# A change to a kernel

A Trainium2 kernel in Tile. Each change is traced through the code before it is run; then its result is given, and at the end why.

## The inputs

From the reference program:

~~~python
D_MODEL = 1024
BATCH = 1
SEQ = 128
DEPTH = 2
DEC_BATCH = 1
DEC_SEQ = 512
PAST_LEN = 128
GRID_W = 64
HEAD_DIM = 64
N_EVEN = (DEPTH + 1) // 2
N_ODD = DEPTH // 2
H_A = 8
Q_RANK = 256
KV_RANK = 128
NOPE_A = 64
ROPE_A = 32
V_A = 64
QK_A = NOPE_A + ROPE_A
H_B = 8
NA_ROWS = 8
NA_COLS = 16
H_C = 8
KV_C = 2
H_D = 8
KV_D = 2
SWA_HALF = 128
QBLOCK = 128
ROPE_THETA = 10000.0
EPS = 1e-6
NEG_INF = -1e30
EVEN_SPLITS = (Q_RANK, KV_RANK, ROPE_A, H_A * V_A, H_B * HEAD_DIM, H_B * HEAD_DIM, H_B * HEAD_DIM, H_B * HEAD_DIM)
EVEN_IN = sum(EVEN_SPLITS)
EVEN_MIX = H_A * V_A + H_B * HEAD_DIM
ODD_SPLITS = (H_C * HEAD_DIM, KV_C * HEAD_DIM, KV_C * HEAD_DIM, H_C * HEAD_DIM, H_D * HEAD_DIM, KV_D * HEAD_DIM, KV_D * HEAD_DIM, H_D * HEAD_DIM)
ODD_IN = sum(ODD_SPLITS)
ODD_MIX = H_C * HEAD_DIM + H_D * HEAD_DIM
kernel_name = 'hybrid_diffusion_prefix_trunk_step'
~~~

The reference program's inputs, by name, type and shape:

~~~text
x_prompt: float32 [1, 128, 1024]
x_sample: float32 [1, 512, 1024]
cache_mla_ckv: float32 [1, 1, 128, 128]
cache_mla_krope: float32 [1, 1, 128, 32]
cache_na_k: float32 [1, 1, 8, 128, 64]
cache_na_v: float32 [1, 1, 8, 128, 64]
cache_gqa_k: float32 [1, 1, 2, 128, 64]
cache_gqa_v: float32 [1, 1, 2, 128, 64]
cache_swa_k: float32 [1, 1, 2, 128, 64]
cache_swa_v: float32 [1, 1, 2, 128, 64]
c: float32 [1, 1024]
c_ctx: float32 [1024]
norm_g: float32 [2, 1024]
w_mod: float32 [2, 1024, 3072]
b_mod: float32 [2, 3072]
w_in_even: float32 [1, 1024, 2976]
mla_qa_g: float32 [1, 256]
w_q_up: float32 [1, 256, 768]
mla_kva_g: float32 [1, 128]
w_kv_up: float32 [1, 128, 1024]
mla_q_g: float32 [1, 96]
mla_k_g: float32 [1, 96]
na_q_g: float32 [1, 64]
na_k_g: float32 [1, 64]
na_rpb: float32 [1, 8, 15, 31]
w_out_even: float32 [1, 1024, 1024]
w_in_odd: float32 [1, 1024, 2560]
gqa_q_g: float32 [1, 64]
gqa_k_g: float32 [1, 64]
swa_q_g: float32 [1, 64]
swa_k_g: float32 [1, 64]
swa_sink: float32 [1, 8]
w_out_odd: float32 [1, 1024, 1024]
~~~

## The kernel

This version passes the check below. Parts that the changes do not touch are left out, as marked.

~~~python
from contextlib import ExitStack
import numpy as np
import concourse.bass as bass
import concourse.tile as tile
from concourse import mybir
from concourse._compat import with_exitstack
F32 = mybir.dt.float32
F32R = mybir.dt.float32r
AF = mybir.ActivationFunctionType
OP = mybir.AluOpType
AX = mybir.AxisListType
PSUM = bass.MemoryType.PSUM
DRAM = bass.MemoryType.DRAM
# ... lines 14 to 19 stand in the diff
R_QA, R_KVA, R_NAK, R_MQ, R_MK = 0, 256, 384, 512, 576
R_GQ, R_GK, R_SQ, R_SK, R_SINK, N_ROWS = 640, 768, 896, 1024, 1152, 1160
@with_exitstack
def trunk_kernel(ctx: ExitStack, tc: tile.TileContext, a: dict):
    nc = tc.nc
    V, S, G, T = nc.vector, nc.scalar, nc.gpsimd, nc.tensor
    dma = nc.sync.dma_start
    def pool(name, side="left", bufs=1, space=None):
        kw = dict(name=name, bufs=bufs, reuse_waits="tile")
        if space is not None:
            kw["space"] = space
        else:
            kw["side"] = side
        return tc.alloc_tile_pool(**kw)
    psum = pool("psum", space=PSUM)
    def ps_s():
        return psum.tile([128, 2, 512], F32, tag="S", name="ps_s", bufs=2)
    def ps_t():
        return psum.tile([128, 512], F32, tag="T", name="ps_t", bufs=4)
    def ps_o():
# ... lines 40 to 45 stand in the diff
    wp = pool("wp")
    ident = const.tile([128, 128], F32, name="ident")
    cols = const.tile([128, N_COLS], F32, name="cols")
    cT = const.tile([128, 8, 2], F32, name="cT")
    sel = const.tile([128, 2], F32, name="sel")
    sc = const.tile([128, 8, 32], F32, name="sc")
    bs1 = const.tile([128, 16], F32, name="bs1")
    modS = const.tile([128, 2, 8, 2], F32, name="modS")
    modB = const.tile([128, 2, 8, 2], F32, name="modB")
    modG = const.tile([128, 2, 8, 2], F32, name="modG")
    gcol = const.tile([128, 4], F32, name="gcol")
    S.preload_act_table_set("natural_log_exp_and_others")
    dma(out=cT, in_=a["cT"])
    dma(out=cols, in_=a["cols"])
    dma(out=ident, in_=a["ident"])
    dma(out=sel, in_=a["sel"])
    V.memset(sc, 0.0)
    ce = const.tile([128, 8, 2], F32, name="ce")
    S.activation(out=ce, in_=cT, func=AF.Exp, scale=-1.0)
    V.tensor_scalar(out=ce, in0=ce, scalar1=1.0, scalar2=None, op0=OP.add)
    V.reciprocal(out=ce, in_=ce)
    V.tensor_tensor(out=sc[:, :, 0:2], in0=cT, in1=ce, op=OP.mult)
    for l in range(2):
        V.tensor_scalar(out=bs1[:, 8 * l:8 * l + 8], in0=cols[:, C_B + 24 * l + 8:C_B + 24 * l + 16],
                        scalar1=1.0, scalar2=None, op0=OP.add)
    V.tensor_scalar(out=gcol[:, 0:1], in0=cols[:, C_NAQ:C_NAQ + 1], scalar1=-(64 ** -0.5), scalar2=None, op0=OP.mult)
    V.tensor_scalar(out=gcol[:, 1:2], in0=cols[:, C_NAK:C_NAK + 1], scalar1=1.0, scalar2=None, op0=OP.mult)
    V.tensor_scalar(out=gcol[:, 2:3], in0=cols[:, C_MQ:C_MQ + 1], scalar1=-(96 ** -0.5), scalar2=None, op0=OP.mult)
    V.tensor_scalar(out=gcol[:, 3:4], in0=cols[:, C_MK:C_MK + 1], scalar1=1.0, scalar2=None, op0=OP.mult)
# ... lines 75 to 77 left out
        S.activation(out=y, in_=x, func=AF.Ln)
        S.activation(out=y, in_=y, func=AF.Exp, scale=-0.5)
        V.scalar_tensor_tensor(out=t, in0=y, scalar=-0.5, in1=y, op0=OP.mult, op1=OP.mult)
        V.tensor_tensor(out=t, in0=t, in1=x, op=OP.mult)
        V.scalar_tensor_tensor(out=y, in0=t, scalar=1.5, in1=y, op0=OP.add, op1=OP.mult)
        return y
    def rstd(p, ss, n, d, nm):
        r = p.tile([128, n], F32, tag="rs" + nm, name="rs", bufs=2)
        V.tensor_scalar(out=r, in0=ss, scalar1=1.0 / d, scalar2=EPS, op0=OP.mult, op1=OP.add)
        return rsqrt(p, r, n, nm)
    def seg(src, off, n, nseg=1, stride=0):
        X = src.shape[1]
        def f(k):
            return bass.AP(tensor=src.tensor, offset=src.offset + k * 128 * X + off,
                           ap=[[X, 128], [stride, nseg], [1, n]])
# ... lines 93 to 95 left out
    for p in range(4):
        chunks["BP%d" % p] = (seg(we, 928 + 128 * p, 128, 4, 512), 4, 128)
    chunks["GA"] = (seg(we, 416, 512), 1, 512)
    chunks["E0"] = (seg(we, 0, 416), 1, 416)
    chunks["C1"] = (seg(wo, 0, 256, 2, 512), 2, 256)
    chunks["GC"] = (seg(wo, 768, 512), 1, 512)
    chunks["C2"] = (seg(wo, 256, 256, 2, 1536), 2, 256)
    chunks["D1"] = (seg(wo, 1280, 512), 1, 512)
    chunks["GD"] = (seg(wo, 2048, 512), 1, 512)
# ... lines 105 to 112 stand in the diff
        i = st["load"]
        if i >= len(pieces):
            return
        st["load"] += 1
        c, k = pieces[i]
        f, ns, n = chunks[c]
        t = wp.tile([128, 512], F32, tag="raw", name="raw", bufs=NRAW)
        dma(out=t[:, 0:ns * n].rearrange("p (s n) -> p s n", s=ns), in_=f(k))
        raws[i] = t
    def split_w(dst_hi, dst_lo, src, i):
        S.activation(out=dst_hi, in_=src, func=AF.Copy)
        (V if i % 2 else G).tensor_tensor(out=dst_lo, in0=src, in1=f32(dst_hi), op=OP.subtract)
    wextra = []
    def wtile():
# ... lines 127 to 132 left out
        return wp.tile([128, 2, 512], F32R, tag="W", name="W", bufs=NW)
    def conv():
        i = st["conv"]
        if i >= len(pieces):
            return
        st["conv"] += 1
        c, k = pieces[i]
        _, ns, n = chunks[c]
        w = ns * n
        t = wtile()
        r = raws.pop(i)
        split_w(t[:, 0, 0:w], t[:, 1, 0:w], r[:, 0:w], i)
        W[c, k] = t
        load_raw()
    PASS = ((0, 0), (0, 1), (1, 0))
    def wmod_load(p, l, c0s, n, bufs):
        t = p.tile([128, 8, len(c0s) * n], F32, tag="wm", name="wm", bufs=bufs)
        src = a["w_mod"]
        for i, c0 in enumerate(c0s):
# ... lines 152 to 160 left out
        S.activation(out=out, in_=ps[:, 0:n], func=AF.Copy)
# ... lines 162 to 164 left out
        V.tensor_scalar(out=modS[:, l, j, :], in0=ps[:, 0:2], scalar1=bs1[:, 8 * l + j:8 * l + j + 1],
                        scalar2=cols[:, C_G + 8 * l + j:C_G + 8 * l + j + 1], op0=OP.add, op1=OP.mult)
        V.tensor_scalar(out=modB[:, l, j, :], in0=ps[:, 2:4], scalar1=cols[:, C_B + 24 * l + j:C_B + 24 * l + j + 1],
                        scalar2=None, op0=OP.add)
# ... lines 169 to 184 left out
    def xrow(x, t, perm):
        if t == 4:
            return a["x_prompt"]
        src = a["x_sample"]
        if perm:
            return bass.AP(tensor=src.tensor, offset=src.offset + 16 * t * D, ap=[[D, 16], [64 * D, 8], [1, D]])
        return src[128 * t:128 * t + 128, :]
    def norm_rows(p, x):
        j = p.tile([128, 1024], F32, tag="junk", name="junk", bufs=1)
        ss = p.tile([128, 1], F32, tag="nss", name="nss", bufs=2)
        S.activation(out=j, in_=x, func=AF.Square, accum_out=ss)
        r = rstd(p, ss, 1, D, "n")
        V.tensor_scalar(out=x, in0=x, scalar1=r, scalar2=None, op0=OP.mult)
    def h_evac(hT, l, j, n0, n, ps, p, v):
        sc_, sh_ = modS[:, l, j, v:v + 1], modB[:, l, j, v:v + 1]
        hi, lo = hT[:, j, 0, n0:n0 + n], hT[:, j, 1, n0:n0 + n]
        S.activation(out=hi, in_=ps, func=AF.Identity, scale=sc_, bias=sh_)
        t = p.tile([128, 512], F32, tag="h32", name="h32", bufs=2)
        V.tensor_scalar(out=t[:, 0:n], in0=ps, scalar1=sc_, scalar2=sh_, op0=OP.mult, op1=OP.add)
        G.tensor_tensor(out=lo, in0=t[:, 0:n], in1=f32(hi), op=OP.subtract)
    def tok_units(hT, t, c, c0, c1, getps, post, last):
        box = {}
        def unit(k0):
            def f():
                if k0 == 0:
                    box["ps"] = getps()
                ps = box["ps"]
                for k in (k0, k0 + 1):
                    for i, (x, y) in enumerate(PASS):
                        T.matmul(ps[:, 0:c1 - c0], lhsT=hT[:, k, x, 128 * t:128 * t + 128],
                                 rhs=W[c, k][:, y, c0:c1], start=(k == 0 and i == 0), stop=(k == 7 and i == 2))
                if last:
                    conv()
                    conv()
                if k0 == 6:
# ... lines 220 to 226 stand in the diff
                if hf == 0 and k0 == 0:
                    box["g"] = dst()
                if k0 == 0:
                    box["ps"] = ps_c()
                ps, g = box["ps"], box["g"]
                for k in (k0, k0 + 1):
                    for i, (x, y) in enumerate(PASS):
                        T.matmul(ps[:, 0:320], lhsT=W[c, k][:, x, c0:c0 + 128],
                                 rhs=hT[:, k, y, 320 * hf:320 * hf + 320],
                                 start=(k == 0 and i == 0), stop=(k == 7 and i == 2))
                if last and hf == 1:
                    conv()
# ... lines 239 to 245 stand in the diff
                    V.tensor_tensor(out=gs, in0=ps[:, 0:320], in1=e, op=OP.mult)
            return f
        return [(6 * 320 / 2.4, unit(hf, k)) for hf in range(2) for k in (0, 2, 4, 6)]
    filler = []
    credit = [0.0]
    def fill(ns):
        credit[0] += ns
        while filler and credit[0] > 0:
            c, f = filler.pop(0)
            f()
            credit[0] -= c
    def drain():
        fill(1e9)
        credit[0] = 0.0
    def emit(units):
        for _, f in units:
            f()
    evn = [0]
    def copy_ps(out, in_):
        evn[0] += 1
        if evn[0] % 2:
            V.tensor_copy(out, in_)
        else:
            S.activation(out=out, in_=in_, func=AF.Copy)
    def softmax_fin(P, den, n, w):
        V.reciprocal(out=den, in_=den)
        G.tensor_tensor(out=P, in0=P, in1=den[:, :, None].to_broadcast([128, n, w]), op=OP.mult)
# ... lines 273 to 279 left out
    def band_pair(p, Q, KH, KL, Vt, nb, sink, y, g, perm, budget, mid=None):
# ... lines 281 to 283 left out
        def scores(j):
# ... lines 285 to 296 left out
            P = p.tile([128, 2, 512], F32, tag="P", name="P", bufs=3)
            m = p.tile([128, 2], F32, tag="m", name="m", bufs=4)
            den = p.tile([128, 2], F32, tag="den", name="den", bufs=4)
            if j < 4:
                n0 = BANDS[j][3]
                for e in range(2):
                    V.tensor_tensor_reduce(out=P[:, e, 0:w], in0=s[:, e, 0:w], in1=nb[e][:, n0:n0 + w], scale=1.0,
                                           scalar=3e38 if sink is None else sink[e][1], op0=OP.add, op1=OP.min,
                                           accum_out=m[:, e:e + 1])
                src = P
            else:
# ... lines 308 to 311 left out
                src = s
            for e in range(2):
                S.activation(out=P[:, e, 0:w], in_=src[:, e, 0:w], func=AF.Exp, scale=-1.0, bias=m[:, e:e + 1],
                             accum_out=den[:, e:e + 1])
# ... lines 316 to 343 left out
        def out():
            o = ps_o()
            parts = (("c", 0, 2, 0), ("c", 11, 2, 256), (0, 1, 2, 0), (1, 2, 3, 0), (2, 6, 3, 128), (3, 10, 2, 256))
# ... lines 347 to 373 left out
    class Full:
        def __init__(self, p, npair, prep, score, Vt, y, gates, perm, budget, glist=None, g0=0):
# ... lines 376 to 381 left out
        def s_step(self, h, t):
# ... lines 383 to 385 left out
            P = p.tile([128, 640], F32, tag="P", name="P", bufs=4)
# ... lines 387 to 389 left out
            S.activation(out=P.rearrange("p (u n) -> p u n", u=2), in_=s[:, :, 0:320], func=AF.Exp, scale=-1.0, bias=m,
                         accum_out=den)
# ... lines 392 to 394 left out
        def p_step(self, i):
# ... lines 396 to 399 left out
            P = p.tile([128, 2, 128], F32, tag="Pp", name="Pp", bufs=1)
# ... lines 401 to 403 left out
            for e in range(2):
                S.activation(out=P[:, e, :], in_=s[:, e, 0:128], func=AF.Exp, scale=-1.0, bias=m[:, e:e + 1],
                             accum_out=den[:, e:e + 1])
            softmax_fin(P, den, 2, 128)
            self.Pp[i] = P
        def t_step(self, h, t):
# ... lines 410 to 413 left out
            P = self.P[h, t]
# ... lines 415 to 423 left out
        def pt_step(self, i):
            p = self.p
            P = self.Pp.pop(i)
# ... lines 427 to 443 left out
        def run(self):
            steps = []
            for i in range(self.npair):
                steps += [(2 * i, t) for t in range(4)] + [("p", i)] + [(2 * i + 1, t) for t in range(4)]
            LAG = 2
            self.prep(0)
            self.prep(1)
            for n in range(len(steps) + LAG):
                if n < len(steps):
                    x = steps[n]
                    if x[0] == "p":
                        self.p_step(x[1])
                    else:
                        self.s_step(*x)
                        if x[1] == 0 and 0 < x[0] < 2 * self.npair - 1:
                            self.prep(x[0] + 1)
                fill(self.budget)
                if n >= LAG:
                    x = steps[n - LAG]
                    if x[0] == "p":
                        self.pt_step(x[1])
                    else:
                        self.t_step(*x)
                        if x[0] % 2 and x[1] == 3:
                            fill(self.budget)
                            self.out(x[0] // 2)
    def hi_lo(p, hi, lo, src, gain=None):
# ... lines 471 to 476 left out
    def acopy(out, in_, gain=None):
        if gain is None:
            S.activation(out=out, in_=in_, func=AF.Copy)
        else:
            S.activation(out=out, in_=in_, func=AF.Copy, scale=gain)
    def lo_of(out, src, hi, gain=None):
# ... lines 483 to 492 left out
    def k_dup(K, e, dst, src, gain=None):
        a0, a1 = 64 * e, 64 * e + 64
        gn = None if gain is None else gain[a0:a1]
        for h0 in (0, 64):
            acopy(dst(K[h0:h0 + 64]), src[a0:a1], gn)
    def transposes(ps, srcs):
        for i, s in enumerate(srcs):
            w = s.shape[1]
            T.transpose(ps[0:w, 128 * i:128 * i + 128], s, ident)
    y0 = pool("y0", side="right")
    hp = pool("hT0", side="right")
# ... lines 504 to 512 stand in the diff
        gB.append(bp.tile([128, 640], F32, tag="gB", name="gB", bufs=2))
        return gB[-1]
    def new_gA():
        gA.append(ga.tile([128, 640], F32, tag="gA", name="gA", bufs=4))
        return gA[-1]
    sp = pool("start")
# ... lines 519 to 525 left out
        dma(out=x, in_=xrow(None, t, True))
# ... lines 527 to 549 left out
    def start_proj(j):
        for i, (x, y) in enumerate(PASS):
            for t in range(5):
                T.matmul(accs[t][:, 0:384], lhsT=hT[:, j, x, 128 * t:128 * t + 128], rhs=W["BP0", j][:, y, 0:384],
                         start=(j == 0 and i == 0), stop=(j == 7 and i == 2), skip_group_check=True)
    for j in range(8):
        ms = start_mod(j)
        start_h(j, ms)
        conv()
        if j + 3 < 8:
            start_load(j + 3)
        if j > 0:
            start_proj(j - 1)
    start_proj(7)
# ... lines 564 to 569 stand in the diff
    maskB = bp.tile([128, 896], F32, name="maskB")
    nakrow = bp.tile([128, 128], F32, name="nakrow")
    rows = a["rows"]
    def brow(t, r0, n):
        dma(out=t, in_=bass.AP(tensor=rows.tensor, offset=rows.offset + r0, ap=[[0, 128], [1, n]]))
    dma(out=naK, in_=a["nakT"])
    dma(out=naV, in_=a["nav"])
    dma(out=maskB, in_=a["maskB"])
    brow(nakrow, R_NAK, 128)
# ... lines 579 to 582 left out
    def b_post(p):
        def f(t, ps):
            S.activation(out=vv[p][:, t, :], in_=ps[:, 256:384], func=AF.Copy)
            q = qk[p][:, t, :]
            V.tensor_copy(q, ps[:, 0:256])
            sq = bp.tile([128, 256], F32, tag="sq", name="sq", bufs=2)
            S.activation(out=sq, in_=q, func=AF.Square)
            ss = bp.tile([128, 4], F32, tag="ss", name="ss", bufs=2)
            V.tensor_reduce(out=ss, in_=sq.rearrange("p (h d) -> p h d", h=4), axis=AX.X, op=OP.add)
            r = rstd(bp, ss, 4, 64, "b")
            qv = q.rearrange("p (h d) -> p h d", h=4)
            G.tensor_tensor(out=qv, in0=qv, in1=r[:, :, None].to_broadcast([128, 4, 64]), op=OP.mult)
            if t == 4:
                kn = bp.tile([128, 128], F32, tag="kn", name="kn", bufs=1)
                G.tensor_tensor(out=kn, in0=q[:, 128:256], in1=nakrow, op=OP.mult)
                dma(out=a["new_na_k"][2 * p:2 * p + 2].rearrange("h t d -> t h d"),
                    in_=kn.rearrange("t (h d) -> t h d", h=2))
                dma(out=a["new_na_v"][2 * p:2 * p + 2].rearrange("h t d -> t h d"),
                    in_=vv[p][:, 4, :].rearrange("t (h d) -> t h d", h=2))
        return f
    def b_prep(p):
        gq, gk = gcol[:, 0:1], gcol[:, 1:2]
        Q, KH = [], []
        for e in range(2):
            Q.append(bp.tile([128, 640], F32R, tag="Q", name="Q", bufs=2))
            KH.append(bp.tile([128, 896], F32R, tag="KH", name="KH", bufs=2))
        KL = bp.tile([128, 896], F32R, tag="KL", name="KL", bufs=1)
# ... lines 610 to 629 left out
    def b_bias(p):
        nb = []
        for e in range(2):
            r = bp.tile([128, 384], F32, tag="rpb", name="rpb", bufs=2)
            dma(out=r, in_=a["rpbT"][2 * p + e])
            t = bp.tile([128, 1152], F32, tag="nb", name="nb", bufs=2)
            G.memset(t[:, 256:384], 0.0)
            G.memset(t[:, 768:896], 0.0)
            G.tensor_tensor(out=t[:, 0:256], in0=maskB[:, 0:256], in1=r[:, 0:256], op=OP.subtract)
            G.tensor_tensor(out=t[:, 384:768], in0=maskB[:, 256:640], in1=r, op=OP.subtract)
# ... lines 640 to 666 stand in the diff
    Av = at.tile([128, 6, 8, 64], F32, name="Av")
    ep = pool("ep")
    wq = ep.tile([128, 2, 2, 768], F32R, name="wq")
# ... lines 670 to 703 stand in the diff
        j = ep.tile([128, 32], F32, tag="kj", name="kj", bufs=2)
        S.activation(out=j, in_=kr[:, t, :], func=AF.Square, accum_out=krs[:, t:t + 1])
        V.tensor_scalar(out=krs[:, t:t + 1], in0=krs[:, t:t + 1], scalar1=96 * EPS, scalar2=None, op0=OP.add)
        rot = ep.tile([128, 32], F32, tag="rot", name="rot", bufs=2)
        tt = min(t, 4)
        V.tensor_tensor(out=rot, in0=kr[:, t, :], in1=tabs[:, 2, tt, :], op=OP.mult)
        if t < 4:
            m2 = ep.tile([128, 32], F32, tag="m2", name="m2", bufs=2)
            V.tensor_tensor(out=m2[:, 0:16], in0=kr[:, t, 16:32], in1=tabs[:, 3, tt, 0:16], op=OP.mult)
            V.tensor_tensor(out=m2[:, 16:32], in0=kr[:, t, 0:16], in1=tabs[:, 3, tt, 16:32], op=OP.mult)
            V.tensor_tensor(out=rot, in0=rot, in1=m2, op=OP.add)
        return rot
    def e_kv(t, lhs):
        ps = ps_s()
        for u in range(2):
            for i, (x, y) in enumerate(PASS):
                T.matmul(ps[:, u, :], lhsT=lhs(x), rhs=wkv[:, y, 512 * u:512 * u + 512], start=(i == 0), stop=(i == 2))
        rot = e_rope_k(t)
        pv = ps.rearrange("p u (h x) -> p (u h) x", x=128)
        S.activation(out=Av[:, t], in_=pv[:, :, 64:128], func=AF.Copy)
        sq = ep.tile([128, 8, 96], F32, tag="esq", name="esq", bufs=1)
        S.activation(out=sq[:, :, 0:64], in_=pv[:, :, 0:64], func=AF.Square)
        ss = ep.tile([128, 8], F32, tag="ess", name="ess", bufs=2)
        V.tensor_reduce(out=ss, in_=sq[:, :, 0:64], axis=AX.X, op=OP.add)
        V.tensor_scalar(out=ss, in0=ss, scalar1=krs[:, t:t + 1], scalar2=1.0 / 96, op0=OP.add, op1=OP.mult)
        r = rsqrt(ep, ss, 8, "k")
        rb = r[:, :, None]
        V.tensor_tensor(out=Ak[:, t, :, 0:64], in0=pv[:, :, 0:64], in1=rb.to_broadcast([128, 8, 64]), op=OP.mult)
        G.tensor_tensor(out=Ak[:, t, :, 64:96], in0=rot[:, None, :].to_broadcast([128, 8, 32]),
                        in1=rb.to_broadcast([128, 8, 32]), op=OP.mult)
    def e_q(t, LT):
        ps = ps_s()
# ... lines 736 to 742 left out
        sq = ep.tile([128, 8, 96], F32, tag="esq", name="esq", bufs=1)
        pq = ps[:, :, 0:384]
        S.activation(out=sq.rearrange("p (u h) d -> p u (h d)", u=2), in_=pq, func=AF.Square)
        ss = ep.tile([128, 8], F32, tag="ess", name="ess", bufs=2)
        V.tensor_reduce(out=ss, in_=sq, axis=AX.X, op=OP.add)
        r = rstd(ep, ss, 8, 96, "q")
        for u in range(2):
            V.tensor_tensor(out=Aq[:, t, 4 * u:4 * u + 4, :], in0=ps[:, u, 0:384].rearrange("p (h d) -> p h d", h=4),
                            in1=r[:, 4 * u:4 * u + 4, None].to_broadcast([128, 4, 96]), op=OP.mult)
        x = Aq[:, t, :, 64:96]
        cg = tabs[:, 0, t, None, :].to_broadcast([128, 8, 32])
        if t == 4:
            G.tensor_tensor(out=x, in0=x, in1=cg, op=OP.mult)
            return
        m1 = ep.tile([128, 8, 32], F32, tag="qm1", name="qm1", bufs=1)
        m2 = ep.tile([128, 8, 32], F32, tag="qm2", name="qm2", bufs=1)
        G.tensor_tensor(out=m1, in0=x, in1=cg, op=OP.mult)
        for i in range(2):
# ... lines 761 to 783 stand in the diff
        transposes(ps, [l[:, 128 * i:128 * i + 128] for i in range(3)])
        LT = ep.tile([128, 2, 384], F32R, tag="LT", name="LT", bufs=1)
# ... lines 786 to 805 stand in the diff
            box = {}
            def ld(i=i, box=box):
                if what == "gate":
                    box["wm"] = wmod_load(p, l, (2048 + 256 * i,), 256, 2)
                else:
                    box["wm"] = wmod_load(p, l, (1024 + 128 * i, 128 * i), 128, 2)
            def mv(i=i, box=box):
                ms = p.tile([128, 256], F32, tag="ms", name="ms", bufs=1)
                matvec(box["wm"], 256, ms, ps_c())
                (mod_G if what == "gate" else mod_T)(l, i, ms, ps_c())
# ... lines 816 to 821 left out
        def f(i=i, mv=mv):
            mv()
            if i + 2 < len(mods):
                mods[i + 2][0]()
# ... lines 826 to 828 left out
    def a_prep(h):
# ... lines 830 to 841 left out
    def a_score(h, t, s):
        t_ = AK[h]
        if t == 4:
            for i, (x, y) in enumerate(PASS):
                T.matmul(s, lhsT=t_[x][:, 1280:1408], rhs=t_[y][:, 640:768], start=(i == 0), stop=(i == 2))
            return
        for i, (x, y) in enumerate(PASS):
# ... lines 849 to 872 stand in the diff
        for t in range(5):
            if t < 4:
# ... lines 875 to 894 stand in the diff
    at.release()
    ga.release()
    hp = pool("hT1")
# ... lines 898 to 907 stand in the diff
        ss = op.tile([128, 1], F32, tag="nss", name="nss", bufs=2)
        S.activation(out=xn, in_=x, func=AF.Square, accum_out=ss)
        r = rstd(op, ss, 1, D, "n")
        V.tensor_scalar(out=xn, in0=x, scalar1=r, scalar2=None, op0=OP.mult)
        pend.append((t, xn))
    def l1_h():
        t, xn = pend.pop(0)
        v = int(t == 4)
        for q in range(2):
            ps = ps_t()
            for i in range(4):
                j = 4 * q + i
                T.transpose(ps[:, 128 * i:128 * i + 128], xn[:, 128 * j:128 * j + 128], ident)
            for i in range(4):
                h_evac(hT1, 1, 4 * q + i, 128 * t, 128, ps[:, 128 * i:128 * i + 128], op, v)
    pend = []
    def l1_done(t, x):
# ... lines 925 to 934 stand in the diff
    yCt = y1.tile([128, 4, 640], F32, name="yCt")
    ropeO = cp.tile([128, 2, 5, 64], F32, name="ropeO")
    orow = cp.tile([128, 520], F32, name="orow")
    nsink = cp.tile([128, 8], F32, name="nsink")
    qscale = cp.tile([128, 1], F32, name="qscale")
    ctxk = cp.tile([128, 2, 128], F32, name="ctxk")
    ctxv = cp.tile([128, 2, 128], F32, name="ctxv")
    kvC = cp.tile([128, 5, 256], F32, name="kvC")
    kvD = cp.tile([128, 5, 256], F32, name="kvD")
    dma(out=ropeO, in_=a["ropeO"])
    brow(orow, R_GQ, 520)
    dma(out=ctxk[:, 0, :], in_=a["gkT"])
    dma(out=ctxk[:, 1, :], in_=a["skT"])
    dma(out=ctxv[:, 0, :], in_=a["gv"])
    dma(out=ctxv[:, 1, :], in_=a["sv"])
    V.tensor_scalar(out=nsink, in0=orow[:, 512:520], scalar1=-1.0, scalar2=None, op0=OP.mult)
    V.memset(qscale, -(64 ** -0.5))
    gC, gD = [], []
    def new_g(lst):
        def f():
            lst.append(cp.tile([128, 640], F32, tag="g", name="g", bufs=4))
            return lst[-1]
        return f
    otabs = {}
    def tables(i):
        t = cp.tile([128, 2, 5, 64], F32, tag="tab%d" % (i % 2), name="tab", bufs=1)
        for u in range(2):
            r0 = 128 * i + 64 * u
# ... lines 963 to 988 stand in the diff
        return z.rearrange("p (h d) -> p h d", d=64)
    def kv_out(kv, kname, vname):
        for nm, c0 in ((kname, 0), (vname, 128)):
# ... lines 992 to 1016 stand in the diff
        pq, pp = ps_t(), ps_t()
        transposes(pq, [src[:, t, 128 * i:128 * i + 128] for t in range(4)])
        transposes(pp, [src[:, 4, 128 * i:128 * i + 128]])
        for e in range(2):
            q_stack(Q[e], e, pq, 0, 512, qscale)
            q_stack(Q[e], e, pp[:, 0:128], 512, 640, qscale)
        return Q
    def k_prep(kv, ctx_k, front):
        KH = [cp.tile([128, 896], F32R, tag="KH", name="KH", bufs=2) for _ in range(2)]
        KL = [cp.tile([128, 896], F32R, tag="KL", name="KL", bufs=2) for _ in range(2)]
# ... lines 1027 to 1029 left out
        for e in range(2):
            h0, h1 = 64 * e, 64 * e + 64
            for src, c0, n in ((pk, 128, 512), (pp[:, 0:128], 768, 128), (ctx_k, 640, 128), (ctx_k, 0, 128)):
                if c0 == 0 and not front:
                    continue
                k_dup(KH[e], e, lambda z: z[:, c0:c0 + n], src)
                for b in (0, 64):
                    lo_of(KL[e][b:b + 64, c0:c0 + n], src[h0:h1], KH[e][h0:h1, c0:c0 + n])
        return KH, KL
    tables(0)
# ... lines 1040 to 1047 stand in the diff
    for t in range(5):
        filler.extend(tok_units(hT1, t, "C2", 0, 512, ps_c, cpost(qc[1], kvD, 0, 3, ("new_swa_k", "new_swa_v")), t == 4))
    c2 = pool("c2", side="right")
    KHc, KLc = k_prep(kvC, ctxk[:, 0, :], False)
    fill(6000)
    Qc = {}
    def c_score(h, t, s):
        e, kvh = h % 2, h // 4
        q, hs = Qc[h], slice(64 * e, 64 * e + 64)
        qs = slice(128 * t, 128 * t + 128)
# ... lines 1058 to 1065 left out
    def Vc(kc, h):
        c0 = 64 * (h // 4)
# ... lines 1068 to 1070 left out
    def c_half(i, budget):
        def prep(h):
# ... lines 1073 to 1077 left out
    drain()
    tables(2)
    qd = [new_qt(), new_qt()]
    for t in range(5):
        filler.extend(tok_units(hT1, t, "D1", 0, 512, ps_c, dpost(qd), t == 4))
    for i in range(3):
        filler.extend(gate_units(hT1, "GD", 128 * i, new_g(gD), cp, False))
    c_half(1, 2300)
    drain()
    emit(gate_units(hT1, "GD", 384, new_g(gD), cp, True))
    c2.release()
    hp.release()
# ... lines 1090 to 1101 stand in the diff
        def Vt(kc, e, p=p):
            c0 = 64 * (p // 2)
            if kc == "c":
                return ctxv[:, 1, c0:c0 + 64]
            return kvD[:, 4 if kc == "p" else kc, 128 + c0:192 + c0]
        def mid(p=p):
            if p < 3:
# ... lines 1109 to 1122 stand in the diff
         ("new_swa_k", (2, 128, 64)), ("new_swa_v", (2, 128, 64))]
_SHAPES = [(1, 128, 1024), (1, 512, 1024), (1, 1, 128, 128), (1, 1, 128, 32), (1, 1, 8, 128, 64), (1, 1, 8, 128, 64),
           (1, 1, 2, 128, 64), (1, 1, 2, 128, 64), (1, 1, 2, 128, 64), (1, 1, 2, 128, 64)]
def _constants():
    out = {"ident": np.eye(128, dtype=np.float32)}
    sel = np.zeros((128, 2), np.float32)
# ... lines 1129 to 1152 left out
    for j, k0, n in ((3, 32, 256), (1, 0, 384), (0, 0, 256)):
        qc = 16 * j + q // 8
        kc = k0 + np.arange(n) // 8
        cs = np.clip(qc - 8, 0, 48)[:, None]
# ... lines 1157 to 1216 left out
~~~

## The check

Each version is built for the chip and then run in the instruction-level simulator with its race detector on. The run must end, and the outputs must be finite and agree with the reference within bounds. A version can fail by a data race, a semaphore race, a deadlock, NaN or inf, wrong values, a read of memory that it has not written, or a refusal by the build. The simulator fills memory that was never written with NaN and refuses most reads of bytes that still belong to an earlier tile. Tile gives a tile its slot at its first write; tiles of one tag take their slots in the order in which the code first writes them, while other ready work may be reordered; a deadlock over slots is found when the kernel is built. The race detector takes semaphore waits and drains, with what follows from them, as order. Queue order serves between TensorE's matmuls and transposes, except in the row-tile case below; on another engine it does not order a compute instruction's write after an earlier compute instruction's read, whatever the distance. It also counts as data races, when nothing orders them, two engines on one PSUM bank and 32-partition quadrant, reads included; two matmuls from different row tiles of one tiling mode into one bank and quadrant; and two Pool instructions in which different Q7 cores both read or both write the same 16 partitions, the cores being counted from each operand's start partition. A wait on an engine's compute instruction covers its earlier compute instructions. Most reads of SBUF or PSUM bytes last written under another tensor's name are refused, padding included.

## Change 1, to the kernel above

~~~diff
--- before.py
+++ after.py
@@ -14,6 +14,8 @@
 D = 1024
 EPS = 1e-6
 BIG = 1e30
+BUDA = 1150
+BUDD = 950
 NW = 9
 NRAW = 4
 C_G, C_B, C_NAQ, C_NAK, C_MQ, C_MK, N_COLS = 0, 16, 64, 65, 66, 67, 68
@@ -40,6 +42,10 @@
         return psum.tile([128, 512], F32, tag="T", name="ps_o", bufs=4)
     def ps_c():
         return psum.tile([128, 512], F32, tag="T", name="ps_c", bufs=4)
+    alt = [0]
+    def ps_x():
+        alt[0] += 1
+        return ps_o() if alt[0] % 2 else ps_c()
     def f32(ap):
         return ap.bitcast(F32)
     const = pool("const")
@@ -105,8 +111,12 @@
     for l, w in ((0, a["w_out_even"]), (1, a["w_out_odd"])):
         for hf in range(2):
             chunks["WO%d%d" % (l, hf)] = (seg(w, 512 * hf, 512), 1, 512)
-    order = ["BP0", "BP1", "BP2", "BP3", "GA", "E0", "WO00", "WO01", "C1", "GC", "C2", "D1", "GD", "WO10", "WO11"]
-    pieces = [(c, k) for c in order for k in range(8)]
+    EARLY = (range(4, 8), range(4))
+    LATE = (range(4), range(4, 8))
+    def wo_pieces(l):
+        return [("WO%d%d" % (l, hf), k) for ks in (EARLY[l], LATE[l]) for hf in range(2) for k in ks]
+    pieces = [(c, k) for c in ("BP0", "BP1", "BP2", "BP3", "E0", "GA") for k in range(8)] + wo_pieces(0)
+    pieces += [(c, k) for c in ("C1", "GC", "C2", "D1", "GD") for k in range(8)] + wo_pieces(1)
     raws, W = {}, {}
     st = {"load": 0, "conv": 0}
     def load_raw():
@@ -220,7 +230,7 @@
                     post(t, ps)
             return f
         return [(6 * (c1 - c0) / 2.4, unit(k)) for k in (0, 2, 4, 6)]
-    def gate_units(hT, c, c0, dst, p, last):
+    def gate_units(hT, c, c0, dst, p, last, bufs=2):
         box = {}
         def unit(hf, k0):
             def f():
@@ -239,7 +249,7 @@
                     conv()
                 if k0 == 6:
                     gs = g[:, 320 * hf:320 * hf + 320]
-                    e = p.tile([128, 320], F32, tag="ge", name="ge", bufs=2)
+                    e = p.tile([128, 320], F32, tag="ge", name="ge", bufs=bufs)
                     S.activation(out=e, in_=ps[:, 0:320], func=AF.Exp, scale=-1.0)
                     S.activation(out=e, in_=e, func=AF.Ln, bias=1.0)
                     S.activation(out=e, in_=e, func=AF.Exp, scale=-1.0)
@@ -504,9 +514,9 @@
     hT = hp.tile([128, 8, 2, 640], F32R, name="hT")
     yAt = y0.tile([128, 4, 640], F32, name="yAt")
     yBt = y0.tile([128, 4, 640], F32, name="yBt")
+    upraw = yAt.rearrange("p a n -> p (a n)")
     yA = [yAt[:, i, :] for i in range(4)]
     yB = [yBt[:, i, :] for i in range(4)]
-    ga = pool("ga")
     gA = []
     gB = []
     def new_gB():
@@ -564,6 +574,7 @@
     for _ in range(NW - 8):
         conv()
     sp.release()
+    e0p = pool("e0p", side="right")
     bp = pool("bp")
     naK = bp.tile([128, 4, 128], F32, name="naK")
     naV = bp.tile([128, 512], F32, name="naV")
@@ -640,27 +651,55 @@
             G.tensor_tensor(out=t[:, 896:1152], in0=maskB[:, 640:896], in1=r[:, 128:384], op=OP.subtract)
             nb.append(t)
         return nb
+    erow = e0p.tile([128, 384], F32, name="erow")
+    kr = e0p.tile([128, 6, 32], F32, name="kr")
+    brow(erow, R_QA, 384)
+    dma(out=kr[:, 5, :], in_=a["krope_c"])
+    lats = {}
+    def e0_post(t, ps):
+        j = bp.tile([128, 256], F32, tag="sq", name="sq", bufs=2)
+        ss = e0p.tile([128, 2], F32, tag="ess2", name="ess2", bufs=2)
+        S.activation(out=j, in_=ps[:, 0:256], func=AF.Square, scale=1.0 / 16, accum_out=ss[:, 0:1])
+        S.activation(out=j[:, 0:128], in_=ps[:, 256:384], func=AF.Square, scale=128 ** -0.5, accum_out=ss[:, 1:2])
+        S.activation(out=kr[:, t, :], in_=ps[:, 384:416], func=AF.Copy)
+        r = rstd(e0p, ss, 2, 1, "l")
+        l = e0p.tile([128, 384], F32, tag="lat", name="lat", bufs=5)
+        V.scalar_tensor_tensor(out=l[:, 0:256], in0=ps[:, 0:256], scalar=r[:, 0:1], in1=erow[:, 0:256],
+                               op0=OP.mult, op1=OP.mult)
+        V.scalar_tensor_tensor(out=l[:, 256:384], in0=ps[:, 256:384], scalar=r[:, 1:2], in1=erow[:, 256:384],
+                               op0=OP.mult, op1=OP.mult)
+        if t == 4:
+            dma(out=a["new_mla_ckv"], in_=l[:, 256:384])
+            dma(out=a["new_mla_krope"], in_=kr[:, 4, :])
+        lats[t] = l
+    dma(out=upraw[:, 0:1024], in_=a["w_kv_up"])
+    for k in range(2):
+        dma(out=upraw[:, 1024 + 768 * k:1792 + 768 * k], in_=a["w_q_up"][128 * k:128 * k + 128, :])
     b_new(0)
     for t in range(5):
         b_post(0)(t, accs[t])
     for p in range(4):
+        if p == 0:
+            emit(gate_units(hT, "BP%d" % p, 384, new_gB, bp, True))
         nb = b_bias(p)
         prep = b_prep(p)
-        emit(gate_units(hT, "BP%d" % p, 384, new_gB, bp, True))
+        if p > 0:
+            emit(gate_units(hT, "BP%d" % p, 384, new_gB, bp, True))
         if p < 3:
             b_new(p + 1)
             for t in range(5):
                 filler.extend(tok_units(hT, t, "BP%d" % (p + 1), 0, 384, ps_c, b_post(p + 1), False))
         else:
-            for i in range(4):
-                filler.extend(gate_units(hT, "GA", 128 * i, new_gA, bp, i == 3))
+            for t in range(5):
+                filler.extend(tok_units(hT, t, "E0", 0, 416, ps_c, e0_post, t == 4))
         def Vt(kc, e, p=p):
             if kc == "c":
                 return naV[:, 128 * p + 64 * e:128 * p + 64 * e + 64]
             return vv[p][:, 4 if kc == "p" else kc, 64 * e:64 * e + 64]
-        band_pair(bp, *prep, Vt, nb, None, yB[p], gB[p], True, 3600 if p < 3 else 4300)
+        band_pair(bp, *prep, Vt, nb, None, yB[p], gB[p], True, 3600)
         drain()
     bp.release()
+    ga = pool("ga")
     at = pool("at")
     Aq = at.tile([128, 5, 8, 96], F32, name="Aq")
     Ak = at.tile([128, 6, 8, 96], F32, name="Ak")
@@ -670,34 +709,18 @@
     wkv = ep.tile([128, 2, 1024], F32R, name="wkv")
     ropeE = ep.tile([128, 2, 5, 32], F32, name="ropeE")
     tabs = ep.tile([128, 4, 5, 32], F32, name="tabs")
-    erow = ep.tile([128, 512], F32, name="erow")
     krow = ep.tile([128, 128], F32, name="krow")
-    kr = ep.tile([128, 6, 32], F32, name="kr")
     ckT = ep.tile([128, 128], F32, name="ckT")
     ck2 = ep.tile([128, 2, 128], F32R, name="ck2")
     dma(out=ropeE, in_=a["ropeE"])
-    brow(erow[:, 0:384], R_QA, 384)
     brow(krow, R_MQ, 128)
     dma(out=ckT, in_=a["ckvT"])
-    dma(out=kr[:, 5, :], in_=a["krope_c"])
     for i in range(4):
         base, r0 = ropeE[:, i % 2], (i // 2) * 64 + (i % 2) * 32
         G.tensor_tensor(out=tabs[:, i], in0=base, in1=krow[:, None, r0:r0 + 32].to_broadcast([128, 5, 32]), op=OP.mult)
-    for i in range(5):
-        r = wp.tile([128, 512], F32, tag="raw", name="upraw", bufs=NRAW)
-        if i < 2:
-            dma(out=r, in_=a["w_kv_up"][:, 512 * i:512 * i + 512])
-            hi, lo = wkv[:, 0, 512 * i:512 * i + 512], wkv[:, 1, 512 * i:512 * i + 512]
-            split_w(hi, lo, r, i)
-        else:
-            k, c0 = divmod(512 * (i - 2), 768)
-            done = 0
-            while done < 512:
-                n = min(512 - done, 768 - c0)
-                dma(out=r[:, done:done + n], in_=a["w_q_up"][128 * k:128 * k + 128, c0:c0 + n])
-                split_w(wq[:, k, 0, c0:c0 + n], wq[:, k, 1, c0:c0 + n], r[:, done:done + n], i)
-                done += n
-                k, c0 = k + 1, 0
+    split_w(wkv[:, 0, :], wkv[:, 1, :], upraw[:, 0:1024], 0)
+    for k in range(2):
+        split_w(wq[:, k, 0, :], wq[:, k, 1, :], upraw[:, 1024 + 768 * k:1792 + 768 * k], 1)
     hi_lo(ep, ck2[:, 0, :], ck2[:, 1, :], ckT)
     krs = ep.tile([128, 6], F32, name="krs")
     def e_rope_k(t):
@@ -761,23 +784,6 @@
             G.tensor_tensor(out=m2[:, :, 16 * i:16 * i + 16], in0=Aq[:, t, :, 80 - 16 * i:96 - 16 * i],
                             in1=tabs[:, 1, t, None, 16 * i:16 * i + 16].to_broadcast([128, 8, 16]), op=OP.mult)
         V.tensor_tensor(out=x, in0=m1, in1=m2, op=OP.add)
-    lats = {}
-    def e0_post(t, ps):
-        j = ep.tile([128, 256], F32, tag="ej", name="ej", bufs=1)
-        ss = ep.tile([128, 2], F32, tag="ess2", name="ess2", bufs=2)
-        S.activation(out=j, in_=ps[:, 0:256], func=AF.Square, scale=1.0 / 16, accum_out=ss[:, 0:1])
-        S.activation(out=j[:, 0:128], in_=ps[:, 256:384], func=AF.Square, scale=128 ** -0.5, accum_out=ss[:, 1:2])
-        S.activation(out=kr[:, t, :], in_=ps[:, 384:416], func=AF.Copy)
-        r = rstd(ep, ss, 2, 1, "l")
-        l = ep.tile([128, 384], F32, tag="lat", name="lat", bufs=3)
-        V.scalar_tensor_tensor(out=l[:, 0:256], in0=ps[:, 0:256], scalar=r[:, 0:1], in1=erow[:, 0:256],
-                               op0=OP.mult, op1=OP.mult)
-        V.scalar_tensor_tensor(out=l[:, 256:384], in0=ps[:, 256:384], scalar=r[:, 1:2], in1=erow[:, 256:384],
-                               op0=OP.mult, op1=OP.mult)
-        if t == 4:
-            dma(out=a["new_mla_ckv"], in_=l[:, 256:384])
-            dma(out=a["new_mla_krope"], in_=kr[:, 4, :])
-        lats[t] = l
     def e_up(t):
         l = lats.pop(t)
         ps = ps_t()
@@ -786,20 +792,51 @@
         hi_lo(ep, LT[:, 0, :], LT[:, 1, :], ps[:, 0:384])
         e_q(t, LT)
         e_kv(t, lambda x: LT[:, x, 256:384])
-    for t in range(7):
-        if t < 5:
-            emit(tok_units(hT, t, "E0", 0, 416, ps_c, e0_post, t == 4))
-        if t == 1:
-            e_kv(5, lambda x: ck2[:, x, :])
-        if t >= 2:
-            e_up(t - 2)
+    for i in range(4):
+        filler.extend(gate_units(hT, "GA", 128 * i, new_gA, ep, i == 3, 1))
+    e_kv(5, lambda x: ck2[:, x, :])
+    for t in range(5):
+        e_up(t)
+        fill(5200)
+    drain()
     ep.release()
+    e0p.release()
     hp.release()
-    wxa = pool("wxa", side="right")
     ap = pool("ap")
-    wextra.append((wxa, "Wa", 3))
-    for _ in range(3):
-        conv()
+    partd = pool("partd", space=DRAM)
+    parts = [partd.tile([640, 1024], F32, name="part%d" % l) for l in range(2)]
+    def split_y(p, yt, src, t, i):
+        S.activation(out=yt[:, :, 0, :], in_=src[:, :, 128 * t:128 * t + 128], func=AF.Copy)
+        (V if i % 2 else G).tensor_tensor(out=yt[:, :, 1, :], in0=src[:, :, 128 * t:128 * t + 128],
+                                          in1=f32(yt[:, :, 0, :]), op=OP.subtract)
+    def part_units(l, src, p):
+        out = []
+        for t in range(5):
+            for hf in range(2):
+                box = {}
+                def unit(u, t=t, hf=hf, box=box, ybox=[None]):
+                    def f():
+                        if u == 0:
+                            if hf == 0:
+                                yts[t] = p.tile([128, 4, 2, 128], F32R, tag="ytp", name="ytp", bufs=2)
+                                split_y(p, yts[t], src, t, t)
+                            box["ps"] = ps_c()
+                        ps = box["ps"]
+                        for i in (2 * u, 2 * u + 1):
+                            k = EARLY[l][i]
+                            for j, (x, y) in enumerate(PASS):
+                                T.matmul(ps, lhsT=yts[t][:, i, x, :], rhs=W["WO%d%d" % (l, hf), k][:, y, :],
+                                         start=(i == 0 and j == 0), stop=(i == 3 and j == 2))
+                            if t == 4:
+                                conv()
+                        if u == 1:
+                            c = p.tile([128, 512], F32, tag="part", name="part", bufs=2)
+                            copy_ps(c, ps)
+                            dma(out=parts[l][128 * t:128 * t + 128, 512 * hf:512 * hf + 512], in_=c)
+                    return f
+                out += [(1280, unit(0)), (1280, unit(1))]
+        return out
+    yts = {}
     def mod_units(p, l, what):
         out = []
         for i in range(4 if what == "gate" else 8):
@@ -849,24 +886,27 @@
             for u in range(2):
                 T.matmul(s[:, u, 0:320], lhsT=t_[x][:, 768 + 128 * t:896 + 128 * t], rhs=t_[y][:, 320 * u:320 * u + 320],
                          start=(i == 0), stop=(i == 2))
-    Full(ap, 4, a_prep, a_score, lambda kc, h: Av[:, kc, h, :], yA, gA, True, 450).run()
+    pu = part_units(0, yBt, ap)
+    mix = filler[:]
+    filler.clear()
+    while mix or pu:
+        filler.extend(mix[:1] + pu[:1])
+        del mix[:1], pu[:1]
+    Full(ap, 4, a_prep, a_score, lambda kc, h: Av[:, kc, h, :], yA, gA, True, BUDA).run()
     drain()
-    def out_proj(l, ys, p, xin, done):
+    def out_proj(l, src, p, xin, done):
         gbs = [gate_rows(l, p, v) for v in range(2)]
-        ysp = {}
-        xres = {}
+        ysp, xres, pres = {}, {}, {}
         def split(t):
-            yt = p.tile([128, 8, 2, 128], F32R, tag="yt", name="yt", bufs=2)
-            for j in range(2):
-                src = ys[j][:, :, 128 * t:128 * t + 128]
-                hi, lo = yt[:, 4 * j:4 * j + 4, 0, :], yt[:, 4 * j:4 * j + 4, 1, :]
-                S.activation(out=hi, in_=src, func=AF.Copy)
-                (V if j else G).tensor_tensor(out=lo, in0=src, in1=f32(hi), op=OP.subtract)
-            ysp[t] = yt
+            ysp[t] = p.tile([128, 4, 2, 128], F32R, tag="yt", name="yt", bufs=2)
+            split_y(p, ysp[t], src, t, t)
         def load(t):
             x = p.tile([128, 1024], F32, tag="xres", name="xres", bufs=3)
             dma(out=x, in_=xin(t))
             xres[t] = x
+            x = p.tile([128, 1024], F32, tag="pres", name="pres", bufs=3)
+            dma(out=x, in_=parts[l][128 * t:128 * t + 128, :])
+            pres[t] = x
         load(0)
         load(1)
         split(0)
@@ -875,20 +915,18 @@
                 split(t + 1)
             if t < 3:
                 load(t + 2)
-            n = 0
             for hf in range(2):
-                ps = ps_c()
-                c = "WO%d%d" % (l, hf)
-                for k in range(8):
-                    for i, (u, v) in enumerate(PASS):
-                        T.matmul(ps, lhsT=ysp[t][:, k, u, :], rhs=W[c, k][:, v, :],
-                                 start=(k == 0 and i == 0), stop=(k == 7 and i == 2))
-                    n += 1
-                    if t == 4 and n <= NW:
+                ps = ps_x()
+                for i, k in enumerate(LATE[l]):
+                    for j, (u, v) in enumerate(PASS):
+                        T.matmul(ps, lhsT=ysp[t][:, i, u, :], rhs=W["WO%d%d" % (l, hf), k][:, v, :],
+                                 start=(i == 0 and j == 0), stop=(i == 3 and j == 2))
+                    if t == 4:
                         conv()
+                cs = slice(512 * hf, 512 * hf + 512)
                 tmp = p.tile([128, 512], F32, tag="otmp", name="otmp", bufs=2)
-                cs = slice(512 * hf, 512 * hf + 512)
-                V.tensor_tensor(out=tmp, in0=ps, in1=gbs[int(t == 4)][:, cs], op=OP.mult)
+                V.tensor_tensor(out=tmp, in0=ps, in1=pres[t][:, cs], op=OP.add)
+                V.tensor_tensor(out=tmp, in0=tmp, in1=gbs[int(t == 4)][:, cs], op=OP.mult)
                 G.tensor_tensor(out=xres[t][:, cs], in0=xres[t][:, cs], in1=tmp, op=OP.add)
             done(t, xres[t])
     ap.release()
@@ -898,10 +936,11 @@
     hT1 = hp.tile([128, 8, 2, 640], F32R, name="hT1")
     x1d = pool("x1d", space=DRAM)
     x1 = x1d.tile([640, 1024], F32, name="x1")
-    op = pool("op")
-    wextra.append((op, "Wo", 4))
+    wxc = pool("wxc")
+    wextra.append((wxc, "Wc", 4))
     for _ in range(4):
         conv()
+    op = pool("op")
     def l1_norm(t, x):
         dma(out=x1[128 * t:128 * t + 128, :], in_=x)
         xn = op.tile([128, 1024], F32, tag="xn", name="xn", bufs=2)
@@ -925,10 +964,9 @@
         if pend:
             l1_h()
         l1_norm(t, x)
-    out_proj(0, (yAt, yBt), op, lambda t: xrow(None, t, False), l1_done)
+    out_proj(0, yAt, op, lambda t: xrow(None, t, False), l1_done)
     l1_h()
     op.release()
-    wxa.release()
     y0.release()
     y1 = pool("y1", side="right")
     cp = pool("cp", side="right")
@@ -963,26 +1001,34 @@
             G.tensor_tensor(out=t[:, u], in0=ropeO[:, u], in1=orow[:, None, r0:r0 + 64].to_broadcast([128, 5, 64]),
                             op=OP.mult)
         otabs[i] = t
-    def rope_o(x, n, t, tab):
+    def rope_o(m1, m2, x, n, t, tab):
         def tb(u, c0, c1):
             return tab[:, u, t, None, c0:c1].to_broadcast([128, n, c1 - c0])
-        if t == 4:
-            G.tensor_tensor(out=x, in0=x, in1=tb(0, 0, 64), op=OP.mult)
-            return
-        m1 = cp.tile([128, 4, 64], F32, tag="m1", name="m1", bufs=1)
-        m2 = cp.tile([128, 4, 64], F32, tag="m2", name="m2", bufs=1)
-        G.tensor_tensor(out=m1[:, 0:n], in0=x, in1=tb(0, 0, 64), op=OP.mult)
-        for i in range(2):
-            V.tensor_tensor(out=m2[:, 0:n, 32 * i:32 * i + 32], in0=x[:, :, 32 - 32 * i:64 - 32 * i],
-                            in1=tb(1, 32 * i, 32 * i + 32), op=OP.mult)
-        V.tensor_tensor(out=x, in0=m1[:, 0:n], in1=m2[:, 0:n], op=OP.add)
-    def norm_heads(x, n):
-        sq = cp.tile([128, 4, 64], F32, tag="m1", name="sq", bufs=1)
-        S.activation(out=sq[:, 0:n], in_=x, func=AF.Square)
-        ss = cp.tile([128, 4], F32, tag="ss", name="ss", bufs=2)
+        V.tensor_tensor(out=m1, in0=x, in1=tb(0, 0, 64), op=OP.mult)
+        if t < 4:
+            for i in range(2):
+                V.tensor_tensor(out=m2[:, :, 32 * i:32 * i + 32], in0=x[:, :, 32 - 32 * i:64 - 32 * i],
+                                in1=tb(1, 32 * i, 32 * i + 32), op=OP.mult)
+    def norm_rope(t, ps, parts):
+        n = sum(x[0] for x in parts)
+        sq = cp.tile([128, 6, 64], F32, tag="sq", name="sq", bufs=1)
+        m1 = cp.tile([128, 6, 64], F32, tag="m1", name="m1", bufs=1)
+        m2 = cp.tile([128, 6, 64], F32, tag="m2", name="m2", bufs=1)
+        S.activation(out=sq[:, 0:n], in_=heads(ps[:, 0:64 * n]), func=AF.Square)
+        h = 0
+        for k, tab, _ in parts:
+            rope_o(m1[:, h:h + k], m2[:, h:h + k], heads(ps[:, 64 * h:64 * (h + k)]), k, t, tab)
+            h += k
+        ss = cp.tile([128, 8], F32, tag="ss", name="ss", bufs=2)
         V.tensor_reduce(out=ss[:, 0:n], in_=sq[:, 0:n], axis=AX.X, op=OP.add)
         r = rstd(cp, ss[:, 0:n], n, 64, "o%d" % n)
-        V.tensor_tensor(out=x, in0=x, in1=r[:, :, None].to_broadcast([128, n, 64]), op=OP.mult)
+        if t < 4:
+            G.tensor_tensor(out=m1[:, 0:n], in0=m1[:, 0:n], in1=m2[:, 0:n], op=OP.add)
+        h = 0
+        for k, _, dst in parts:
+            (G if k == 4 else V).tensor_tensor(out=dst, in0=m1[:, h:h + k],
+                                               in1=r[:, h:h + k, None].to_broadcast([128, k, 64]), op=OP.mult)
+            h += k
     def new_qt():
         return cp.tile([128, 5, 256], F32, tag="qt", name="qt", bufs=3)
     def heads(z):
@@ -992,25 +1038,15 @@
             dma(out=a[nm].rearrange("h t d -> t h d"), in_=heads(kv[:, 4, c0:c0 + 128]))
     def cpost(qdst, kv, gq, gk, names):
         def f(t, ps):
-            S.activation(out=kv[:, t, :], in_=ps[:, 256:512], func=AF.Copy)
-            V.tensor_copy(qdst[:, t, :], ps[:, 0:256])
-            x = heads(qdst[:, t, :])
-            norm_heads(x, 4)
-            rope_o(x, 4, t, otabs[gq])
-            x = heads(kv[:, t, 0:128])
-            norm_heads(x, 2)
-            rope_o(x, 2, t, otabs[gk])
+            acopy(kv[:, t, 128:256], ps[:, 384:512])
+            norm_rope(t, ps, ((4, otabs[gq], heads(qdst[:, t, :])), (2, otabs[gk], heads(kv[:, t, 0:128]))))
             if t == 4:
                 kv_out(kv, *names)
         return f
     def dpost(dsts):
         def f(t, ps):
-            acopy(dsts[0][:, t, :], ps[:, 0:256])
-            V.tensor_copy(dsts[1][:, t, :], ps[:, 256:512])
-            for i in range(2):
-                x = heads(dsts[i][:, t, :])
-                norm_heads(x, 4)
-                rope_o(x, 4, t, otabs[2])
+            for i, d in enumerate(dsts):
+                norm_rope(t, ps[:, 256 * i:256 * i + 256], ((4, otabs[2], heads(d[:, t, :])),))
         return f
     def q_prep(src, i):
         Q = [cp.tile([128, 640], F32R, tag="Q", name="Q", bufs=4) for _ in range(2)]
@@ -1040,8 +1076,9 @@
     tables(1)
     qc = [new_qt(), new_qt()]
     for t in range(5):
-        emit(tok_units(hT1, t, "C1", 0, 512, ps_o if t % 2 else ps_c,
+        emit(tok_units(hT1, t, "C1", 0, 512, ps_x,
                        cpost(qc[0], kvC, 0, 1, ("new_gqa_k", "new_gqa_v")), t == 4))
+    wxc.release()
     for i in range(4):
         filler.extend(gate_units(hT1, "GC", 128 * i, new_g(gC), cp, i == 3))
     tables(3)
@@ -1090,12 +1127,13 @@
     wx2 = pool("wx2")
     y1d = pool("y1d")
     dp = pool("dp")
-    wextra.append((wx2, "Wd", 7))
+    wextra.append((wx2, "Wd", 3))
     yDt = y1d.tile([128, 4, 640], F32, name="yDt")
     maskD = dp.tile([128, 1152], F32, name="maskD")
     dma(out=maskD, in_=a["maskD"])
-    for _ in range(7):
+    for _ in range(3):
         conv()
+    filler.extend(part_units(1, yCt, dp))
     KHd, KLd = k_prep(kvD, ctxk[:, 1, :], True)
     nxt = [q_prep(qd[0], 0)]
     for p in range(4):
@@ -1109,14 +1147,15 @@
                 nxt.append(q_prep(qd[(p + 1) // 2], (p + 1) % 2))
         sink = [(orow[:, 512 + 2 * p + e:513 + 2 * p + e], nsink[:, 2 * p + e:2 * p + e + 1]) for e in range(2)]
         band_pair(dp, nxt[p], [KHd[p // 2]] * 2, [KLd[p // 2]] * 2, Vt, [maskD, maskD], sink, yDt[:, p, :], gD[p],
-                  False, 0, mid)
+                  False, BUDD, mid)
+    drain()
     dp.release()
     cp.release()
     op = pool("op2")
     def l1_out(t, x):
         dma(out=a["y_prompt"] if t == 4 else a["y_sample"][128 * t:128 * t + 128, :], in_=x)
-    out_proj(1, (yCt, yDt), op, lambda t: x1[128 * t:128 * t + 128, :], l1_out)
-    for p in (op, y1d, wx2, y1, x1d, wp, const, psum):
+    out_proj(1, yDt, op, lambda t: x1[128 * t:128 * t + 128, :], l1_out)
+    for p in (op, y1d, wx2, y1, x1d, partd, wp, const, psum):
         p.release()
 _OUTS = [("y_prompt", (128, 1024)), ("y_sample", (512, 1024)), ("new_mla_ckv", (128, 128)), ("new_mla_krope", (128, 32)),
          ("new_na_k", (8, 128, 64)), ("new_na_v", (8, 128, 64)), ("new_gqa_k", (2, 128, 64)), ("new_gqa_v", (2, 128, 64)),
~~~

### Trace

1. Inventory.
- Constants `BUDA`, `BUDD`; `ps_x` alternates `ps_o` and `ps_c`, both PSUM tag "T".
- Weight pieces are reordered: E0 before GA, and WO split into EARLY and LATE halves.
- `gate_units` gains `bufs`; `upraw` is a view of `yAt`; `ga` moves later; `e0p` is new on the right, with `erow`, `kr`, `lat`.
- E0 projection moves into the p == 3 fillers. The p == 0 gate moves earlier. GA becomes filler of the `e_up` loop.
- `part_units` writes DRAM tiles `parts[l]`; `out_proj` does only the LATE half and adds `pres`.
- Extra weight slots: "Wa" dropped, "Wo" becomes "Wc" (4), "Wd" goes from 7 to 3.
- `norm_rope` replaces `norm_heads`, and `rope_o` reads PSUM.
- The release lists change.

2. Weight pieces. Indices: BP 0–31, E0 32–39, GA 40–47, WO0 48–63, C1 64–71, GC 72–79, C2 80–87, D1 88–95, GD 96–103, WO1 104–119, so 120 in all. Conversions: 8 + 1 = 9 at the start. Each BP gate adds 8 (hf == 1, four units, two `conv()`), giving 41 after BP3: E0 whole plus GA 0. E0 at t == 4 gives 49, and GA with i == 3 gives 57, pieces 48–56. `part_units(0)` reads k 4–7 for both hf, which `wo_pieces(0)` places first, at 48–55. They are present.

3. Part 0 at t == 4: `conv()` sits in the `i` loop, 2 units × 2 × 2 hf = 8, giving 65. The call after reading 48 takes the slot of 48, and so on to 55. Live pieces are 56–64, exactly 9. "Wc" adds 4 (65–68). `out_proj` at t == 4 reads 56–63 in that order and adds 8, giving 77. Live: 64–76 = 13 = 9 + 4. This closes exactly.

4. C1 at t == 4 adds 8, giving 85. Does this outrun the slots? The W slots freed by C1 are those of 64, 69, 70, 71, four only; 65–68 were in "Wc". So 77–80 get slots, and 81–84 must wait for GC 72–75, whose readers stand later in the code. Is that a cycle? GC needs 72–79, all converted by then. Its matmuls need `hT1` and a "T" bank, and its evacuation is ready ScalarE work that may be placed ahead of the blocked `split_w`. Raw tiles 81–84 hold the four "raw" slots, but nothing in GC needs a raw tile. After GC, slots hold 80–88, so C2 is whole. The same lead of four recurs: D1 whole after C2, GD whole after D1. No cycle is formed.

5. The end: GC 93, C2 101, D1 109, GD 117, plus "Wd" 3 = 120. The nine W slots hold 104–112. Pieces 113–116 wait for part 1, which reads 104–111 only (EARLY[1] is 0–3). Raw loads for 117–119 wait for the splits of 113–115, and those wait for part 1's t == 4 matmuls. Part 1 depends on `yCt`, 104–111, "T" banks and `dp`, on none of the waiters. Later `conv()` calls return at `i >= len(pieces)`. It is late but acyclic. LATE[1] is read after `drain()`.

6. Contraction halves: does EARLY match the source? The old `ys` pair put `yAt` in k 0–3 and `yBt` in 4–7. Part 0 takes `yBt` with 4–7 and `out_proj` takes `yAt` with 0–3; part 1 takes `yCt` with 0–3 and `yDt` goes with 4–7. Local `i` indexes the y tile and k indexes W. Start and stop cover 4 × 3 matmuls. The gate multiplies after the sum, as before. `yts[t]` is set at hf == 0, and its two buffers rotate after both halves.

7. `parts`: each row block gets two 512-column writes before `pres` reads all 1024, with `drain()` between in the code and a DRAM tile carrying the dependency. `copy_ps` uses VectorE or ScalarE, both able to read PSUM by the Trainium skill's PSUM page; the DMA source `c` is in SBUF. The `pres` addition has one PSUM input.

8. `upraw`: `yAt` is 4 × 640 = 2560 words; 1024 + 2 × 768 = 2560. The three DMAs write it all under the name `yAt`, `split_w` reads it, and attention A writes `yA` afterwards as the same tensor, so WAR is tracked. Split shapes are [128,1024] and [128,768], matching `wkv` and `wq`.

9. E0: `kr[:,5]` and `erow` come from DMA before use; `kr[:,0..4]` come from `e0_post`. All five `lat` tiles live to `e_up`, with bufs = 5. `j` takes `bp`'s "sq" at its usual [128,256]; `bp` is released only after `drain()`. `ga` exists before `new_gA` is first called.

10. `norm_rope`: RMS scaling is per head, so it commutes with the rotation; r·(x·tab0 + swap·tab1) equals the former result. GpSimd touches `m1`, `m2`, `r`, `dst`, all in SBUF; PSUM is read by VectorE and ScalarE only. Could the Square and the VectorE reads collide in one bank? Tile orders two engines on one bank of one tensor. At t == 4 `m2` is neither written nor read. `kv` columns 0–127 come from the k = 2 part and 128–255 from `acopy`. `tables(3)` overwrites tab1 only after C1's readers, in code order.

11. PSUM slots: a part bank spans two filler units while mod units and attention take other "T" banks. Three remain, and gate fillers already span four units. `ps_x` changes only names. No holding cycle is shown.

12. Pool stacks. Right: `y0`, `hT0`, `e0p`, released in reverse. Left: `ga`, `at`, `ep`, `ap`, then `hT1`, `wxc`, `op`; `op` goes first, `wxc` after C1. DRAM: `partd` before `x1d`, released in reverse. Space: in the B phase `e0p`'s main tiles (9984 bytes plus small ones) replace `ga`'s 10240. In `ap`, `ytp` 8192 + `part` 4096 replace 12288 of "Wa". `op` sheds about 8 KiB; `dp` trades 16384 for 12288. The `ep` phase grows by under 3 KiB and `cp` by 2.5 KiB, with 16 KiB of "Wc" present only through C1, before `c2`. The totals rest on lines left out.

13. Weighing: no certain fault appears. The riskiest new access is the first write of piece 81 into a slot still owned by GC 72. It closes because GC's readers need only pieces already converted. The remaining risks are a space refusal and a slot deadlock; the forecast is a pass.

Verdict before the run: it passes the check (chance of passing: 75 in 100).

### Result

The version passed the check.

## Why change 1 passed

A near version deadlocked:

~~~text
DeadlockException: Deadlock detected!
Tile W_3488 (needed by I-3489, InstActivation from kernel.py::133) is waiting for a slot of tag 'W' (without tag= or offset=, a tile's tag is its name) of pool 'wp' (bufs=9); all of that tag's slots are held by W_2436, W_2723, W_2728, W_2739, W_2744, W_2767, W_2772, W_2783, W_2788.
Tile upraw_2863 (needed by I-2864, InstDMACopy from kernel.py::720) is waiting for a slot of tag 'raw' of pool 'wp' (bufs=4); all of that tag's slots are held by raw_2770, raw_2775, raw_2786, raw_2791.
[cut]
~~~

From that version to this one:

~~~diff
--- before.py
+++ after.py
@@ -515,4 +515,5 @@
     yAt = y0.tile([128, 4, 640], F32, name="yAt")
     yBt = y0.tile([128, 4, 640], F32, name="yBt")
+    upraw = yAt.rearrange("p a n -> p (a n)")
     yA = [yAt[:, i, :] for i in range(4)]
     yB = [yBt[:, i, :] for i in range(4)]
@@ -672,4 +673,7 @@
             dma(out=a["new_mla_krope"], in_=kr[:, 4, :])
         lats[t] = l
+    dma(out=upraw[:, 0:1024], in_=a["w_kv_up"])
+    for k in range(2):
+        dma(out=upraw[:, 1024 + 768 * k:1792 + 768 * k], in_=a["w_q_up"][128 * k:128 * k + 128, :])
     b_new(0)
     for t in range(5):
@@ -715,19 +719,7 @@
         base, r0 = ropeE[:, i % 2], (i // 2) * 64 + (i % 2) * 32
         G.tensor_tensor(out=tabs[:, i], in0=base, in1=krow[:, None, r0:r0 + 32].to_broadcast([128, 5, 32]), op=OP.mult)
-    for i in range(5):
-        r = wp.tile([128, 512], F32, tag="raw", name="upraw", bufs=NRAW)
-        if i < 2:
-            dma(out=r, in_=a["w_kv_up"][:, 512 * i:512 * i + 512])
-            hi, lo = wkv[:, 0, 512 * i:512 * i + 512], wkv[:, 1, 512 * i:512 * i + 512]
-            split_w(hi, lo, r, i)
-        else:
-            k, c0 = divmod(512 * (i - 2), 768)
-            done = 0
-            while done < 512:
-                n = min(512 - done, 768 - c0)
-                dma(out=r[:, done:done + n], in_=a["w_q_up"][128 * k:128 * k + 128, c0:c0 + n])
-                split_w(wq[:, k, 0, c0:c0 + n], wq[:, k, 1, c0:c0 + n], r[:, done:done + n], i)
-                done += n
-                k, c0 = k + 1, 0
+    split_w(wkv[:, 0, :], wkv[:, 1, :], upraw[:, 0:1024], 0)
+    for k in range(2):
+        split_w(wq[:, k, 0, :], wq[:, k, 1, :], upraw[:, 1024 + 768 * k:1792 + 768 * k], 1)
     hi_lo(ep, ck2[:, 0, :], ck2[:, 1, :], ckT)
     krs = ep.tile([128, 6], F32, name="krs")
~~~

The place nearest to breaking is the new order: GA is filler inside the `e_up` loop, after the up-projection weights.

After BP3, 41 pieces are converted. E0 at `t == 4` adds eight (41–48), so the nine W slots hold GA 40–47 and piece 48. The near version's message fits: W_2436, then eight more tiles. Raws 49–52 fill the four "raw" slots, matching raw_2770 to raw_2791.

There `upraw` also used tag "raw" of `wp`. `upraw_2863` needs a raw held until piece 49 is split. That split writes a W tile, by count W_3488, which needs a slot that GA's last reads free. GA's later units are queued among `e_up` calls, whose `e_q` and `e_kv` need `wq` and `wkv`, made from `upraw`. The return link is likely the in-order tag "T" shared by `ps_t` and `ps_c`, with the single `LT`; the message is cut before it.

`upraw = yAt.rearrange("p a n -> p (a n)")` breaks the cycle: 1024 + 2 × 768 = 2560 = 4 × 640 words, loaded without a raw slot. `yAt` is free until attention A.

The earlier kernel reached its `upraw` loads with the same slots full (E0 40–47 and piece 48 in "W", raws 49–52 in "raw"). There E0's last reads at `t == 4` free the W slot, and of the calls that need `wq` or `wkv` only `e_kv(5)`, `e_up(0)` and `e_up(1)` stand between the loads and those reads, too few to fill the four "T" banks, so the reads did not wait for `upraw`. The rule is the check's slot rule and the message.

On a chip. No chip run of this version is shown, and a pass in the simulator leaves that open.

The trace in hindsight. The forecast was right. Steps 2 to 5 recount correctly, and the pass bears out the slot argument of step 4 for pieces 81–84. Step 8 adds up `yAt`'s 2560 words and its ordering, but never asks whether `upraw` competes for raw slots, which is the risk the near run exposed; step 13 ranks piece 81 instead. Step 3 and the "Wc" slots of step 4 rest on `wtile` lines left out, and step 12 on unprinted totals. The result settles the open doubts of space and slot deadlock for this build. The trace named no fault for the passing version to carry.

To carry over. When consumers of prefetched weights move behind code that loads through the same staging tag, count the held slots at that load, and check that freeing one does not depend on the load itself.
